# A change to a kernel

A Trainium2 kernel in Tile. Each change is traced through the code before it is run; then its result is given, and at the end why.

## The inputs

From the reference program:

~~~python
D_MODEL = 1024
BATCH = 1
SEQ = 256
DEPTH = 4
N_MIXERS = 3
N_A = (DEPTH + 2) // N_MIXERS
N_B = (DEPTH + 1) // N_MIXERS
N_C = DEPTH // N_MIXERS
DA_HEADS = 8
DA_HEAD_DIM = 64
DA_QK = 2 * DA_HEADS * DA_HEAD_DIM
DA_V = DA_HEADS * 2 * DA_HEAD_DIM
HG_EXPAND = 128
HG_HEADS = D_MODEL // HG_EXPAND
HG_KDIM = HG_EXPAND
HG_VDIM = D_MODEL // HG_HEADS
HG_FDIM = HG_HEADS * HG_KDIM
HG_CHUNK = 64
SW_Q_HEADS = 16
SW_KV_HEADS = 2
SW_HEAD_DIM = 64
SW_GROUP = SW_Q_HEADS // SW_KV_HEADS
SW_WINDOW = 128
SW_IN = SW_Q_HEADS * SW_HEAD_DIM + 2 * SW_KV_HEADS * SW_HEAD_DIM
N_BUCKETS = 32
MAX_DISTANCE = 128
N_BIAS_HEADS = 16
BLOCK = 128
D_FF = 4 * D_MODEL
PLE_DIM = 256
ALPHA = (2 * DEPTH) ** 0.25
BETA = (8 * DEPTH) ** -0.25
LN_EPS = 1e-5
RMS_EPS = 1e-6
kernel_name = "hybrid_diffattn_hgrn2_swa_sink_trunk"
_drawn_inputs = setup_inputs
def setup_inputs(seed: int = 0) -> dict:
    key = jax.random.key(seed)
    ks = jax.random.split(key, 24)
    f32 = jnp.float32
    D = D_MODEL
    def nrm(k, shape, scale):
        return jax.random.normal(k, shape, f32) * scale
    return {
        "x": nrm(ks[0], (BATCH, SEQ, D), 1.0),
        "p": nrm(ks[1], (DEPTH, BATCH, SEQ, PLE_DIM), 1.0),
        "rel_bias": nrm(ks[2], (N_BUCKETS, N_BIAS_HEADS), 0.5),
        "hg_lower_bound": nrm(ks[3], (DEPTH, HG_FDIM), 0.1),
        "da_w_in": nrm(ks[4], (N_A, D, 2 * DA_QK + DA_V), D ** -0.5),
        "da_lambda": nrm(ks[5], (N_A, 4, DA_HEAD_DIM), 0.1),
        "da_subln": 1.0 + nrm(ks[6], (N_A, 2 * DA_HEAD_DIM), 0.02),
        "da_w_out": nrm(ks[7], (N_A, DA_V, D), DA_V ** -0.5 * BETA),
        "hg_w_in": nrm(ks[8], (N_B, D, 2 * HG_FDIM + 2 * D), D ** -0.5),
        "hg_gnorm": 1.0 + nrm(ks[9], (N_B, HG_VDIM), 0.02),
        "hg_w_out": nrm(ks[10], (N_B, D, D), D ** -0.5 * BETA),
        "sw_w_in": nrm(ks[11], (N_C, D, SW_IN), D ** -0.5),
        "sw_sinks": nrm(ks[12], (N_C, SW_Q_HEADS), 0.5),
        "sw_w_out": nrm(ks[13], (N_C, SW_Q_HEADS * SW_HEAD_DIM, D), (SW_Q_HEADS * SW_HEAD_DIM) ** -0.5 * BETA),
        "ln_g": 1.0 + nrm(ks[14], (DEPTH, 2, D), 0.02),
        "ln_b": nrm(ks[15], (DEPTH, 2, D), 0.02),
        "w_up": nrm(ks[16], (DEPTH, D, D_FF), D ** -0.5),
        "w_down": nrm(ks[17], (DEPTH, D_FF, D), D_FF ** -0.5 * BETA),
        "w_ple": nrm(ks[18], (DEPTH, PLE_DIM, D), PLE_DIM ** -0.5 * 0.5),
        "w_ple_gate": nrm(ks[19], (DEPTH, D, D), D ** -0.5),
    }
def setup_inputs(seed=0):
    import zlib
    import numpy as np
    out = dict(_drawn_inputs(seed))
    spreads = {}
    factors = {'hg_lower_bound': 8.0, 'da_subln': 8.0, 'hg_gnorm': 21.524, 'sw_sinks': 8.0}
    for name, (base, spread) in spreads.items():
        noise = np.random.default_rng([zlib.crc32(name.encode()), seed]).standard_normal(out[name].shape)
        drawn = base * np.exp(spread * noise) if base else spread * noise
        out[name] = jnp.asarray(drawn.astype(out[name].dtype))
    for name, factor in factors.items():
        out[name] = (out[name] * factor).astype(out[name].dtype)
    return out
~~~

## The kernel

This version passes the check below. Parts that the changes do not touch are left out, as marked.

~~~python
import math
import numpy as np
import concourse.bass as bass
from concourse import mybir
from concourse.masks import make_identity
F32 = mybir.dt.float32
F32R = mybir.dt.float32r
BF16 = mybir.dt.bfloat16
U8 = mybir.dt.uint8
AF = mybir.ActivationFunctionType
ALU = mybir.AluOpType
PSUM = bass.MemoryType.PSUM
DRAM = bass.MemoryType.DRAM
P = 128
D = 1024
S = 256
KT = D // P
DEPTH = 4
ALPHA = (2 * DEPTH) ** 0.25
LN_EPS = 1e-5
RMS_EPS = 1e-6
NEG = -1.0e30
UL = 384
LEVELS = [1, 2, 4, 8, 16, 32, 64]
CH = 2048
HC = 1024
WBUF = 8
RBUF = 3
LS, LV, RV = 3, 2, 1
TAIL = 3
WARM = 11
NA = (2, 2, 3, 2)
def backward(ap):
    dims = [list(d) for d in ap.ap]
    step, n = dims[-1]
    dims[-1] = [-step, n]
    return bass.AP(ap.tensor, ap.offset + (n - 1) * step, dims)
class Weights:
    def __init__(self, tiles):
        self.tiles = tiles
    def sl(self, o, n):
        h, r = o // HC, o % HC
        return [t[h][:, r : r + n] for t in self.tiles]
class Tokens(list):
    def __init__(self, both):
        super().__init__([both[:, :, 0, :], both[:, :, 1, :]])
        self.both = both
class Trunk:
    def __init__(self, tc, ctx, ins, out):
# ... lines 50 to 59 left out
        self.cp = ec(tc.tile_pool(name="cp", bufs=1))
        self.wp = ec(tc.tile_pool(name="wp", bufs=1))
        self.hp = ec(tc.tile_pool(name="hp", bufs=1))
        self.sp = ec(tc.tile_pool(name="sp", bufs=4))
        self.ps = ec(tc.tile_pool(name="ps", bufs=4, space=PSUM))
        self.dr = ec(tc.tile_pool(name="dr", bufs=1, space=DRAM))
    def nm(self, s):
        self.n += 1
        return f"{s}_{self.n}"
    def mm_ps(self):
        return self.ps.tile([P, 512], F32, name=self.nm("mm"), tag="mm")
    def acc_ps(self):
        return self.ps.tile([P, 512], F32, name=self.nm("acc"), tag="acc")
    def push(self, gen):
        self.queue.append(gen)
        return gen
    def fill(self, us):
        while us > 0.05 and self.queue:
            try:
                us -= next(self.queue[0])
            except StopIteration:
                self.queue.pop(0)
    def fill_to(self, gen):
        while any(g is gen for g in self.queue):
            try:
                next(self.queue[0])
            except StopIteration:
                self.queue.pop(0)
    def fill_all(self):
        while self.queue:
            self.fill_to(self.queue[0])
    def split(self, hi, lo, src):
        return (
            self.nc.scalar.activation(hi, src, AF.Copy),
            self.nc.vector.tensor_tensor(lo, src, hi.bitcast(F32), op=ALU.subtract),
        )
    def mark(self, engine, r, lag):
        self.marks[engine].append((self.wpos + lag, r.ins.name))
    def behind(self, r, engine):
        for n, name in reversed(self.marks[engine]):
            if self.wpos > n:
                self.tc.add_manual_dep(
                    r.ins, name,
                    mybir.DependencyInfo(
                        mybir.DependencyClass.NoSync, mybir.DependencyReason.DATA
                    ),
                    reason="order",
                )
                break
    def raw(self, shape):
        return self.wp.tile(shape, F32, name=self.nm("wr"), tag="wr", bufs=RBUF)
    def preload(self, pieces=1):
        self.ahead.append(self.read_w(pieces))
    def load_w(self, pieces=1, begin=None):
        return self.ahead.pop(0) if self.ahead else self.read_w(pieces, begin)
    def read_w(self, pieces, begin=None):
        nc = self.nc
# ... lines 117 to 120 left out
        def load(o):
            if begin:
                begin(o // size)
            nc.sync.dma_start(raw[:, o : o + size], src[:, o : o + size])
# ... lines 125 to 128 left out
        for o in range(0, CH, HC):
            for t, tag in zip(tiles, ("wh", "wl")):
                t.append(self.wp.tile([P, HC], F32R, name=self.nm(tag), tag=tag, bufs=WBUF))
            step = min(self.step, CH // pieces)
            for r in range(0, HC, step):
                if begin:
                    load(o + r)
                a, b = self.split(
                    tiles[0][-1][:, r : r + step], tiles[1][-1][:, r : r + step],
                    raw[:, o + r : o + r + step],
# ... lines 139 to 142 left out
    def mm3(self, out, l, r, start, stop):
        mm = self.nc.tensor.matmul
        mm(out, l[0], r[0], start=start, stop=False)
        mm(out, l[0], r[1], start=False, stop=False)
        mm(out, l[1], r[0], start=False, stop=stop)
    def tokmm(self, out, hT, kts, blk, w, offs, start, stop, n=512):
        sl = slice(blk * P, blk * P + P)
        for i, kt in enumerate(kts):
            self.mm3(
                out, [x[:, kt, sl] for x in hT], w.sl(offs[i], n),
                start and i == 0, stop and i == len(kts) - 1,
            )
            yield 0.65 * n / 512
    def colmm(self, bank, hT, w, col, width):
        mm = self.nc.tensor.matmul
        ws = [w.sl(kt * width + col, P) for kt in range(KT)]
        for kt, (wh, _) in enumerate(ws):
            mm(bank, wh, hT.both[:, kt].rearrange("p a t -> p (a t)"), start=kt == 0, stop=False)
            yield 0.23
        for kt, (_, wl) in enumerate(ws):
            mm(bank[:, S:], wl, hT[0][:, kt, :], start=False, stop=kt == KT - 1)
            yield 0.12
    def join(self, out, bank, rev=False):
        x = self.wp.tile([P, S], F32, name=self.nm("cr"), tag="cr", bufs=2)
        self.nc.scalar.copy(x, bank[:, S:])
        views = [y.rearrange("p (b t) -> p b t", b=2) for y in (out, bank[:, :S], x)]
        if rev:
            views[1:] = [backward(y) for y in views[1:]]
        self.nc.vector.tensor_tensor(*views, op=ALU.add)
    def col2(self, hT, done):
        w = self.load_w()
        for c in range(2):
            ps = self.mm_ps()
            yield from self.colmm(ps, hT, w, c * P, 256)
            done(c, ps)
    def half(self, hT, evac):
        ws, ps = {}, {}
        for blk, c in ((0, 0), (0, 1), (1, 0), (1, 1)):
            if c not in ws:
                ws[c] = self.load_w()
            if c == 0:
                ps[blk] = self.mm_ps()
            yield from self.tokmm(
                ps[blk], hT, range(4 * c, 4 * c + 4), blk, ws[c],
                [512 * n for n in range(4)], c == 0, c == 1,
            )
            if c == 1:
                evac(blk, ps[blk])
    def first_half(self, evac, pool):
        ps = [self.mm_ps() for _ in range(2)]
        for c in range(2):
            w = self.load_w(4, lambda n: n % 2 or self.load_x(4 * c + n, pool))
            for n in range(4):
                kt = 4 * c + n
                wh, wl = w.sl(512 * n, 512)
                for m, (x, r) in enumerate(((0, wh), (1, wh), (0, wl))):
                    for blk in range(2):
                        self.nc.tensor.matmul(
                            ps[blk], self.hT[x][:, kt, blk * P : blk * P + P], r,
                            start=kt == 0 and m == 0, stop=kt == KT - 1 and m == 2,
# ... lines 203 to 206 left out
    def part(self, hT, w, c, blk, pieces):
        for ps, (o, n) in pieces:
            yield from self.tokmm(
                ps, hT, (2 * c, 2 * c + 1), blk, w, (o, 1024 + o), c == 0, c == 3, n=n
            )
    def new_hT(self):
        t = self.hp.tile([P, KT, 2, S], F32R, name=self.nm("hT"), tag="hT", bufs=2)
        return Tokens(t)
    def load_x(self, k, pool):
        xr = pool.tile([P, 2, S], F32, name=self.nm("qk"), tag="qk", bufs=4)
        self.nc.sync.dma_start(xr, self.ins["xT"][:, k : k + 2])
        self.split(self.hT[0][:, k : k + 2], self.hT[1][:, k : k + 2], xr)
    def setup(self):
        nc, cp = self.nc, self.cp
        self.hT = self.new_hT()
        z = self.wp.tile([P, 512], BF16, name="z", tag="cr", bufs=2)
        nc.vector.memset(z, 0.0)
        pz = self.acc_ps()
        for _ in range(WARM):
            nc.tensor.matmul(pz, z[:, :P], z, start=True, stop=True)
        self.ident = cp.tile([P, P], F32, name="ident")
        make_identity(nc, self.ident)
        self.mhalf = cp.tile([P, 4], F32, name="mhalf")
        nc.gpsimd.memset(self.mhalf, -0.5)
    def bias_rows(self, pool):
        nc, cp, ins = self.nc, self.cp, self.ins
        rb = cp.tile([32, 16], F32, name="rb")
        oh = pool.tile([32, UL], F32, name=self.nm("aT"), tag="aT", bufs=6)
        nc.sync.dma_start(rb, ins["rel_bias"])
        nc.sync.dma_start(oh, ins["onehot"])
        mk = pool.tile([16, 2, UL], F32, name=self.nm("e"), tag="e", bufs=2)
        nc.sync.dma_start(mk, ins["bmask"].rearrange("a i -> (a i)").partition_broadcast(16))
        yield
        pu = self.acc_ps()
        nc.tensor.matmul(pu[:16, :UL], rb, oh, start=True, stop=True)
        self.ud = []
        for a in range(2):
            u = pool.tile([16, UL], F32, name=self.nm("aT"), tag="aT", bufs=6)
# ... lines 245 to 247 left out
            d = self.dr.tile([16, UL], F32, name=f"ud{a}")
# ... lines 249 to 251 left out
    def setup3(self):
        self.h = [self.hp.tile([P, D], F32, name=f"h{b}") for b in range(2)]
        for b in range(2):
            self.nc.sync.dma_start(self.h[b], self.ins["x"][b * P : b * P + P, :])
    def bias_tile(self, pool):
        return pool.tile([P, 16, 256], F32, name=self.nm("bt"), tag="bt", bufs=1)
    def load_bias(self, bt, a, lo, hi):
        d = self.ud[a]
        src = bass.AP(d.tensor, d.offset + lo * UL, [[1, P], [UL, hi - lo], [1, 256]])
        self.nc.sync.dma_start(bt[:, lo:hi], src)
    def load_ln(self, i, j):
        g = self.hp.tile([P, D], F32, name=self.nm("lng"), tag="lng", bufs=1)
        b = self.hp.tile([P, D], F32, name=self.nm("lnb"), tag="lnb", bufs=1)
        self.nc.sync.dma_start(g, self.ins["ln_g"][i, j].partition_broadcast(P))
        self.nc.sync.dma_start(b, self.ins["ln_b"][i, j].partition_broadcast(P))
        return g, b
    def rpow(self, out, var, scale, eps):
        nc = self.nc
        n = var.shape[-1]
        t = self.sp.tile([P, n], F32, name=self.nm("rp"), tag=f"rp{n}")
        nc.vector.tensor_scalar(t, var, scale, eps, op0=ALU.mult, op1=ALU.add)
        nc.gpsimd.tensor_tensor(out, t, self.mhalf[:, :n], op=ALU.pow)
    def to_hT(self, src, blk, hT):
        nc = self.nc
        sl = slice(blk * P, blk * P + P)
        for hf in range(2):
            pt = self.mm_ps()
            for j in range(4):
                c = (hf * 4 + j) * P
                nc.tensor.transpose(pt[:, j * P : j * P + P], src[:, c : c + P], self.ident)
            ks = slice(hf * 4, hf * 4 + 4)
            pv = pt.rearrange("p (k t) -> p k t", k=4)
            self.split(hT[0][:, ks, sl], hT[1][:, ks, sl], pv)
    def layer_norm(self, blk, acc, gb):
        nc = self.nc
        h = self.h[blk]
        st = self.sp.tile([P, 2, 6], F32, name=self.nm("bs"), tag="bs")
# ... lines 289 to 292 left out
        mv = self.sp.tile([P, 2], F32, name=self.nm("mv"), tag="mv")
        nc.vector.bn_aggr(mv, st)
        rs = self.sp.tile([P, 1], F32, name=self.nm("rs"), tag="rs")
# ... lines 296 to 306 left out
    def scores(self, qs, ks):
        ps = [[self.acc_ps() for _ in range(2)] for _ in range(2)]
        sc = [
            [[ps[b][m][:, i * (P + P * b) : (i + 1) * (P + P * b)] for b in range(2)]
# ... lines 311 to 313 left out
        for b in range(2):
            for i in range(2):
                for m in range(2):
                    r = slice(64 * m, 64 * m + 64)
                    self.nc.tensor.matmul(
                        sc[i][m][b], qs[i][r, b * P : b * P + P], ks[i][r, 0 : b * P + P],
                        start=True, stop=True,
                    )
        return sc
    def out_begin(self, oT):
        self.wo, self.po, self.oT = [], {}, oT
    def out_part(self, c, blk):
        def gen():
            if c == 0:
                self.po[blk] = [self.mm_ps() for _ in range(2)]
            if blk == 0:
                self.wo.append(self.load_w())
            yield from self.part(
                self.oT, self.wo[c], c, blk, list(zip(self.po[blk], ((0, 512), (512, 512))))
            )
        return self.push(gen())
# ... lines 335 to 341 left out
        def norm1():
            self.layer_norm(1, self.po[1], gb)
            yield 0.0
# ... lines 345 to 352 left out
    def ple(self, i):
# ... lines 354 to 356 left out
        def gen(blk):
            if blk == 0:
                pr = self.raw([P, 2, S])
                nc.sync.dma_start(pr, self.ins["pT"][i])
                for t in ("prh", "prl"):
                    ph.append(
                        self.wp.tile([P, 2, S], F32R, name=self.nm(t), tag=t, bufs=1)
                    )
                self.split(ph[0], ph[1], pr)
                w.append(self.load_w())
            pp = self.hp.tile([P, D], F32, name=self.nm("pp"), tag=f"pp{blk}")
# ... lines 368 to 375 left out
    def ffn(self, i, last):
        nc, tc = self.nc, self.tc
        hT = self.hT
        NJ = 16
        with tc.tile_pool(name=f"fp{i}", bufs=4) as fp:
            pad = fp.tile([P, 96], F32, name=self.nm("pad"), tag="pad", bufs=1)
            nc.gpsimd.memset(pad[:, :1], 0.0)
            us = {}
            def new_u(j):
                us[j] = [
                    fp.tile([P, 2, S], F32R, name=self.nm(t), tag=t, bufs=TAIL + 2)
                    for t in ("uh", "ul")
                ]
            def relu2(ps, n):
                r = fp.tile([P, 512], F32, name=self.nm("r"), tag="r", bufs=2)[:, :n]
                x = nc.scalar.activation(r, ps, AF.Relu)
                x = nc.vector.tensor_tensor(r, r, r, op=ALU.mult)
                self.mark("v", x, RV)
                return r
            wa = {}
            def up_tok(js, blk):
# ... lines 397 to 402 left out
                kn = KT // len(js)
                for c, w in enumerate(wa[js]):
                    yield from self.tokmm(
                        ps[:, :n], hT, range(kn * c, kn * c + kn), blk, w,
# ... lines 407 to 409 left out
                def fin():
                    for i, j in enumerate(js):
                        pt = self.mm_ps()
                        for c in range(2):
                            o = (2 * i + c) * P
                            nc.tensor.transpose(
                                pt[:, c * P : c * P + P], r[:, o : o + P], self.ident
                            )
                        sl = slice(blk * P, blk * P + P)
                        pv = pt[:, :256].rearrange("p (k t) -> p k t", k=2)
                        self.split(us[j][0][:, :, sl], us[j][1][:, :, sl], pv)
                fins.append(fin)
            def up(j):
                r = fp.tile([P, 512], F32, name=self.nm("r"), tag="r", bufs=2)
                def done(c, ps):
                    self.join(r[:, c * S : c * S + S], ps)
                yield from self.col2(hT, done)
                nc.vector.scalar_tensor_tensor(r, r, 0.0, r, op0=ALU.max, op1=ALU.mult)
                new_u(j)
                self.split(us[j][0], us[j][1], r.rearrange("p (k t) -> p k t", k=2))
            fins = []
            na = NA[i]
# ... lines 432 to 443 left out
            self.fill_all()
            acc = [[self.acc_ps() for _ in range(2)] for _ in range(2)]
            def down(j, w, blk, hf):
                yield from self.tokmm(
                    acc[blk][hf], us[j], (0, 1), blk, w,
                    (hf * 512, 1024 + hf * 512), j == 0, j == NJ - 1,
                )
# ... lines 451 to 487 left out
            for blk in range(2):
# ... lines 489 to 504 left out
                for acc1, (o, n) in pieces:
                    s = slice(o, o + n)
                    sg = fp.tile([P, 512], F32, name=self.nm("sg"), tag="sg", bufs=2)[:, :n]
# ... lines 508 to 514 left out
    def finish_hT(self):
        self.fill(3.25)
        self.to_hT(self.h[1], 1, self.hT)
    def diff_attention(self, i):
# ... lines 519 to 523 left out
        with tc.tile_pool(name=f"ap{i}", bufs=2) as ap:
            hT = self.hT
            v = ap.tile([P, 2, D], F32, name=self.nm("v"), tag="v", bufs=1)
            def vhalf(hf):
                def evac(blk, ps):
                    nc.scalar.copy(v[:, blk, hf * 512 : hf * 512 + 512], ps)
                first = i == 0 and hf == 0
                return self.push(self.first_half(evac, ap) if first else self.half(hT, evac))
# ... lines 532 to 543 left out
            lamt = ap.tile([P, 4, 64], F32, name=self.nm("lam"), tag="lam", bufs=1)
# ... lines 545 to 547 left out
            sub = ap.tile([P, P], F32, name=self.nm("sub"), tag="sub", bufs=1)
            nc.sync.dma_start(sub, ins["da_subln"][j].partition_broadcast(P))
            ls = ap.tile([P, 2], F32, name=self.nm("ls"), tag="ls", bufs=1)
            lj = ap.tile([P, 64], F32, name=self.nm("lj"), tag="lj", bufs=1)
# ... lines 552 to 557 left out
            nlam = ap.tile([P, 1], F32, name=self.nm("nlam"), tag="nlam", bufs=1)
# ... lines 559 to 562 left out
            def qk_gen(hd):
                def done(c, ps):
                    if c == 0:
                        qks[hd] = ap.tile([P, 2, S], F32, name=self.nm("qk"), tag="qk", bufs=4)
                    self.join(qks[hd][:, c, :], ps, c == 0)
                return self.push(self.col2(hT, done))
            def soft2(hd):
                qk = [qks.pop(hd), qks.pop(hd + 1)]
                sc = self.scores([x[:, 0] for x in qk], [x[:, 1] for x in qk])
                for i in range(2):
                    soft(hd + i, sc[i])
            def soft(hd, sc):
                e = ap.tile([P, 2, 384], F32, name=self.nm("e"), tag="e", bufs=2)
                mx = self.sp.tile([P, 2, 2], F32, name=self.nm("mx"), tag="mx")
                sm = self.sp.tile([P, 2, 2], F32, name=self.nm("sm"), tag="sm")
                for b, s in enumerate(spans):
                    for m in range(2):
                        nc.vector.tensor_tensor_reduce(
# ... lines 581 to 585 left out
                for m in range(2):
                    for b, s in enumerate(spans):
                        x = nc.scalar.activation(
                            e[:, m, s], e[:, m, s], AF.Exp, bias=mx[:, b, m : m + 1],
# ... lines 590 to 592 left out
                rec = self.sp.tile([P, 2, 2], F32, name=self.nm("rec"), tag="rec", bufs=8)
                nc.vector.reciprocal(rec, sm)
                cf = self.sp.tile([P, 2], F32, name=self.nm("cf"), tag="cf")
                nc.vector.scalar_tensor_tensor(
                    cf, rec[:, :, 1], nlam, sm[:, :, 0], op0=ALU.mult, op1=ALU.mult
                )
                for b, s in enumerate(spans):
                    nc.vector.scalar_tensor_tensor(
                        e[:, 0, s], e[:, 1, s], cf[:, b : b + 1], e[:, 0, s],
# ... lines 602 to 604 left out
            def attT(hd):
                e = es.pop(hd)
                pt = self.mm_ps()
                for n in range(3):
                    s = slice(n * P, n * P + P)
                    nc.tensor.transpose(pt[:, s], e[:, 0, s], self.ident)
                aT = ap.tile([P, 384], F32, name=self.nm("aT"), tag="aT", bufs=6)
                nc.scalar.copy(aT, pt[:, :384])
                aTs[hd] = aT
            def pv(hd):
                aT, rec = aTs.pop(hd), recs.pop(hd)
                c = slice(hd * P, hd * P + P)
                po = self.acc_ps()
                mm = nc.tensor.matmul
                mm(po[:, 0:P], aT[:, 0:P], v[:, 0, c], start=True, stop=True)
                mm(po[:, P:S], aT[:, P:S], v[:, 0, c], start=True, stop=False)
                mm(po[:, P:S], aT[:, S:384], v[:, 1, c], start=False, stop=True)
                sq = self.sp.tile([P, 2], F32, name=self.nm("sq"), tag="sq")
                o = ap.tile([P, S], F32, name=self.nm("o"), tag="o", bufs=2)
# ... lines 624 to 629 left out
                rs = self.sp.tile([P, 2], F32, name=self.nm("rs2"), tag="rs2")
# ... lines 631 to 640 left out
            def outT(hd):
                o, pt = osb.pop(hd), pos.pop(hd)
                for b in range(2):
                    s = slice(b * P, b * P + P)
                    nc.tensor.transpose(pt[:, S + b * P : S + b * P + P], o[:, s], self.ident)
                self.split(
                    *(x[:, hd, :].rearrange("p (b t) -> p b t", b=2) for x in oT),
                    backward(pt[:, S:].rearrange("p (b t) -> p b t", b=2)),
                )
# ... lines 650 to 698 left out
    def swa(self, i):
# ... lines 700 to 702 left out
        with tc.tile_pool(name=f"ap{i}", bufs=2) as ap:
# ... lines 704 to 708 left out
            kv = ap.tile([P, 2, S], F32, name=self.nm("kv"), tag="kv", bufs=1)
            v = ap.tile([P, 2, P], F32, name=self.nm("v"), tag="v", bufs=1)
            def kv_done(c, ps):
                self.join(kv[:, c, :], ps)
# ... lines 713 to 715 left out
            sk = ap.tile([P, 16], F32, name=self.nm("sk"), tag="sk", bufs=1)
            nc.sync.dma_start(sk, ins["sw_sinks"][0].partition_broadcast(P))
            sk8 = ap.tile([P, 16], F32, name=self.nm("sk8"), tag="sk8", bufs=1)
            nc.vector.tensor_scalar(sk8, sk, 8.0, None, op0=ALU.mult)
            qs, es, aTs = {}, {}, {}
            def q_gen(c):
                def done(n, ps):
                    q = ap.tile([P, S], F32, name=self.nm("q"), tag="q", bufs=6)
                    self.join(q, ps, True)
                    qs[2 * c + n] = q
                return self.push(self.col2(hT, done))
            def soft2(a):
                sc = self.scores([qs.pop(a), qs.pop(a + 1)], [kv[:, 0]] * 2)
                for i in range(2):
                    soft(a + i, sc[i])
            def soft(a, sc):
                e = ap.tile([P, 2, 384], F32, name=self.nm("e"), tag="e", bufs=4)
                mx = self.sp.tile([P, 2, 2], F32, name=self.nm("mx"), tag="mx")
                sm = self.sp.tile([P, 2, 2], F32, name=self.nm("sm"), tag="sm")
# ... lines 735 to 747 left out
                se = self.sp.tile([P, 2, 2], F32, name=self.nm("se"), tag="se")
                nc.vector.tensor_tensor(se, mx, skb[1], op=ALU.add)
                for g in range(2):
                    for b, s in enumerate(spans):
                        nc.scalar.activation(
                            e[:, g, s], e[:, g, s], AF.Exp, bias=mx[:, b, g : g + 1],
                            scale=0.125, accum_out=sm[:, b, g : g + 1],
                        )
                self.mark("s", nc.scalar.activation(se, se, AF.Exp), LS)
                nc.vector.tensor_tensor(sm, sm, se, op=ALU.add)
                nc.vector.reciprocal(sm, sm)
                for g in range(2):
                    for b, s in enumerate(spans):
                        nc.vector.tensor_scalar(
                            e[:, g, s], e[:, g, s], sm[:, b, g : g + 1], None, op0=ALU.mult
                        )
                es[a] = e
            def attT(a):
                e = es.pop(a)
                aTs[a] = []
                for g in range(2):
                    pt = self.acc_ps()
                    for n in range(3):
                        s = slice(n * P, n * P + P)
                        nc.tensor.transpose(pt[:, s], e[:, g, s], self.ident)
                    t = ap.tile([P, 384], F32, name=self.nm("aT"), tag=f"aT{g}", bufs=3)
                    nc.scalar.copy(t, pt[:, :384])
                    aTs[a].append(t)
            def pv(a):
                aT = aTs.pop(a)
                po = self.acc_ps()
                mm = nc.tensor.matmul
                rs = [slice(64 * g, 64 * g + 64) for g in range(2)]
                for r, t in zip(rs, aT):
                    mm(po[r, 0:P], v[:, 0, r], t[:, 0:P], start=True, stop=True)
                for r, t in zip(rs, aT):
                    mm(po[r, P:S], v[:, 0, r], t[:, P:S], start=True, stop=False)
                for r, t in zip(rs, aT):
                    mm(po[r, P:S], v[:, 1, r], t[:, S:384], start=False, stop=True)
                self.split(
                    *(x[:, a, :].rearrange("p (b t) -> p b t", b=2) for x in oT),
                    backward(po[:, :S].rearrange("p (b t) -> p b t", b=2)),
                )
            gens = [q_gen(c) for c in range(4)]
            self.fill_to(kvg)
            self.fill(2.6)
            pt = self.acc_ps()
            for b in range(2):
                s = slice(b * P, b * P + P)
                nc.tensor.transpose(pt[:, s], kv[:, 1, s], self.ident)
            nc.scalar.copy(v.rearrange("p a t -> p (a t)"), pt[:, :S])
            def pv2(a):
                pv(a)
                pv(a + 1)
            def attT2(a):
                attT(a)
                attT(a + 1)
            for a in range(0, 8, 2):
                self.fill_to(gens[a // 2])
                self.fill(1.3)
                if a > 2:
                    pv2(a - 4)
                if a == 6:
                    self.out_begin(oT)
                    for c, blk in ((0, 0), (1, 0), (0, 1)):
                        self.out_part(c, blk)
                soft2(a)
                self.fill(3.25)
                if a > 0:
                    attT2(a - 2)
            self.fill(1.3)
            pv2(4)
            self.fill(1.95)
            attT2(6)
            self.out_part(2, 0)
            self.fill(2.6)
            pv2(6)
            self.fill_all()
            self.out_part(3, 0)
            self.out_end(i, (1, 2, 3))
    def hgrn2(self, i):
        nc, tc, ins = self.nc, self.tc, self.ins
        with tc.tile_pool(name=f"ap{i}", bufs=2) as ap:
            hT = self.hT
            v = ap.tile([P, 2, D], F32, name=self.nm("v"), tag="v", bufs=1)
            sg = ap.tile([P, 2, D], F32, name=self.nm("sgt"), tag="sgt", bufs=1)
            def ihalf(hf):
                def evac(blk, ps):
                    nc.scalar.copy(v[:, blk, hf * 512 : hf * 512 + 512], ps)
                return self.push(self.half(hT, evac))
            i0 = ihalf(0)
            self.finish_hT()
            hl = ap.tile([P, DEPTH, KT], F32, name=self.nm("hl"), tag="hl", bufs=1)
            nc.sync.dma_start(hl, ins["hg_lb"])
            hm = ap.tile([P, KT], F32, name=self.nm("hm"), tag="hm", bufs=1)
            nc.vector.tensor_tensor(hm, hl[:, 0, :], hl[:, 1, :], op=ALU.max)
            for d in range(2, DEPTH):
                nc.vector.tensor_tensor(hm, hm, hl[:, d, :], op=ALU.max)
            for d in range(DEPTH):
                nc.vector.tensor_tensor(hl[:, d, :], hl[:, d, :], hm, op=ALU.subtract)
            nc.scalar.activation(hl, hl, AF.Exp)
            nc.vector.tensor_tensor(hm, hl[:, 0, :], hl[:, 1, :], op=ALU.add)
            for d in range(2, DEPTH):
                nc.vector.tensor_tensor(hm, hm, hl[:, d, :], op=ALU.add)
            nc.vector.reciprocal(hm, hm)
            lb = ap.tile([P, KT], F32, name=self.nm("lb"), tag="lb", bufs=1)
            ol = ap.tile([P, KT], F32, name=self.nm("ol"), tag="ol", bufs=1)
            for d in range(1, i + 1):
                if d == 1:
                    nc.vector.tensor_tensor(lb, hl[:, d, :], hm, op=ALU.mult)
                else:
                    nc.vector.tensor_tensor(ol, hl[:, d, :], hm, op=ALU.mult)
                    nc.vector.tensor_tensor(lb, lb, ol, op=ALU.add)
            nc.vector.tensor_scalar(ol, lb, -1.0, 1.0, op0=ALU.mult, op1=ALU.add)
            gn = ap.tile([P, P], F32, name=self.nm("gn"), tag="gn", bufs=1)
            nc.sync.dma_start(gn, ins["hg_gnorm"][0].partition_broadcast(P))
            NL = len(LEVELS)
            lmask = ap.tile([P, NL, 256], U8, name=self.nm("lm"), tag="lm", bufs=1)
            lmf = self.raw([P, NL, 64])
            nc.sync.dma_start(lmf, ins["lmask"])
            nc.gpsimd.tensor_copy(
                lmask.rearrange("p l (n t) -> p l n t", n=4),
                lmf.unsqueeze(2).to_broadcast([P, NL, 4, 64]),
            )
            odd = ap.tile([P, 64], F32, name=self.nm("odd"), tag="odd", bufs=1)
            nc.sync.dma_start(odd, ins["lmask"][:, 0])
            even = self.ident.rearrange("p (n two) -> p n two", two=2)[:, :, 0]
            oT = self.new_hT()
            def ghalf(hf):
                def evac(blk, ps):
                    t = sg[:, blk, hf * 512 : hf * 512 + 512]
                    nc.scalar.activation(t, ps, AF.Sigmoid)
                    nc.vector.tensor_tensor(t, t, ps, op=ALU.mult)
                    t3 = t.rearrange("p (a d) -> p a d", a=4)
                    nc.vector.tensor_tensor(
                        t3, t3, gn.unsqueeze(1).to_broadcast([P, 4, P]), op=ALU.mult
                    )
                return self.push(self.half(hT, evac))
            qt, Qt, Kt, Ft, At, Xt, ot, Ct, Tt = {}, {}, {}, {}, {}, {}, {}, {}, {}
            def qf_gen(pr):
                qt[pr] = ap.tile([P, 2, S], F32, name=self.nm("hq"), tag="hq")
                Ft[pr] = ap.tile([P, 2, S], F32, name=self.nm("f"), tag="f")
                for a in range(2):
                    hd = 2 * pr + a
                    def done(c, ps):
                        x = ap.tile([P, S], F32, name=self.nm("sig"), tag="sig", bufs=3)
                        self.join(x, ps)
                        if c == 0:
                            y = ap.tile([P, S], F32, name=self.nm("sig"), tag="sig", bufs=3)
                            nc.scalar.activation(y, x, AF.Sigmoid)
                            nc.vector.tensor_tensor(qt[pr][:, a, :], x, y, op=ALU.mult)
                        else:
                            nc.scalar.activation(x, x, AF.Sigmoid)
                            nc.vector.tensor_scalar(
                                Ft[pr][:, a, :], x, ol[:, hd : hd + 1], lb[:, hd : hd + 1],
                                op0=ALU.mult, op1=ALU.add,
                            )
                    yield from self.col2(hT, done)
                Qt[pr] = ap.tile([P, 2, S], F32, name=self.nm("QP"), tag="QP")
                Kt[pr] = ap.tile([P, 2, S], F32, name=self.nm("KS"), tag="KS")
                nc.vector.tensor_scalar(Kt[pr], Ft[pr], -1.0, 1.0, op0=ALU.mult, op1=ALU.add)
                nc.vector.tensor_tensor(Qt[pr], qt[pr], Ft[pr], op=ALU.mult)
                fv = Ft[pr].rearrange("p a (n two) -> p a n two", two=2)
                Qa = Qt[pr].rearrange("p a (n two) -> p a n two", two=2)
                nc.vector.tensor_tensor(
                    Qa[:, :, :, 1], Qa[:, :, :, 1], fv[:, :, :, 0], op=ALU.mult
                )
                Tt[pr] = ap.tile([P, S], F32, name=self.nm("T"), tag="T1", bufs=1)
                nc.vector.tensor_tensor(
                    Tt[pr].rearrange("p (a n) -> p a n", a=2),
                    fv[:, :, :, 0], fv[:, :, :, 1], op=ALU.mult,
                )
                Ct[pr] = C = ap.tile([P, 4, 2, 64], F32, name=self.nm("QC"), tag="QC", bufs=1)
                nc.scalar.copy(
                    C[:, :, 0], qt[pr].rearrange("p a (b n two) -> p (a b) n two", b=2, two=2)[..., 1]
                )
                for n in range(2):
                    nc.scalar.copy(
                        C[:, :, 1].rearrange("p x (n two) -> p x n two", two=2)[..., n],
                        Qt[pr].rearrange("p a (b n x) -> p (a b) n x", b=2, x=4)[..., 2 + n],
                    )
            def decay(pr):
                q, QP, KS, f = qt.pop(pr), Qt.pop(pr), Kt.pop(pr), Ft.pop(pr)
                C, T = Ct.pop(pr), Tt.pop(pr)
                A = ap.tile([P, 4, P], F32, name=self.nm("A"), tag="A", bufs=3)
                A2 = A.rearrange("p a (n two) -> p a n two", two=2)
                def products(x):
                    ps = self.acc_ps()
                    for n in range(4):
                        a, b = n // 2, n % 2
                        r = x(a, b, n)
                        w = r.shape[-1]
                        nc.tensor.matmul(
                            ps[:, n * w : n * w + w], KS[:, a, b * P : b * P + P], r,
                            start=True, stop=True,
                        )
                    return ps
                def grow(x, h, T, half):
                    v = x.rearrange("p a (n two h) -> p (a n) two h", two=2, h=h)[:, :, half, :]
                    t = T.rearrange("p (n two) -> p n two", two=2)
                    nc.vector.tensor_tensor(
                        v, v, t[:, :, 1 - half : 2 - half].to_broadcast([P, 256 // h, h]),
                        op=ALU.mult,
                    )
                qe = q.rearrange("p a (b n two) -> p a b n two", b=2, two=2)[..., 0]
                pd = products(lambda a, b, n: qe[:, a, b])
                grow(KS, 1, f.rearrange("p a t -> p (a t)"), 0)
                nc.vector.tensor_tensor(
                    A2[..., 0], pd[:, :256].rearrange("p (a n) -> p a n", a=4),
                    even.unsqueeze(1).to_broadcast([P, 4, 64]), op=ALU.mult,
                )
                self.fill(1.3)
                pd = products(lambda a, b, n: C[:, n].rearrange("p x n -> p (x n)"))
                grow(KS, 2, T, 0)
                grow(QP, 2, T, 1)
                Tv = T.rearrange("p (n two) -> p n two", two=2)
                T2 = ap.tile([P, P], F32, name=self.nm("T"), tag="T2", bufs=1)
                nc.vector.tensor_tensor(T2, Tv[:, :, 0], Tv[:, :, 1], op=ALU.mult)
                T = T2
                pv = pd.rearrange("p (a x n) -> p a x n", a=4, x=2)
                nc.vector.tensor_tensor(
                    A2[..., 1], pv[:, :, 0], odd.unsqueeze(1).to_broadcast([P, 4, 64]), op=ALU.mult,
                )
                for n in range(2):
                    nc.vector.copy_predicated(
                        A.rearrange("p a (n x) -> p a n x", x=4)[..., 2 + n],
                        lmask[:, 1, :].rearrange("p (a n two) -> p a n two", a=4, two=2)[..., n],
                        pv[:, :, 1].rearrange("p a (n two) -> p a n two", two=2)[..., n],
                    )
                self.fill(1.3)
                for lv, h in list(enumerate(LEVELS))[2:]:
                    runs = [(0, 32), (64, 96)] if h == 32 else [(0, 64 if h == 64 else P)]
                    pl = self.acc_ps()
                    Qr = QP.rearrange("p a (n two h) -> p a n two h", two=2, h=h)
                    for a in range(2):
                        for b in range(2):
                            n = 2 * a + b
                            g = 64 // h // len(runs)
                            w = 64 // len(runs)
                            for r, (lo, hi) in enumerate(runs):
                                o = n * 64 + r * w
                                n0 = (b * len(runs) + r) * g
                                nc.tensor.matmul(
                                    pl[lo:hi, o : o + w],
                                    KS[:, a, b * P + lo : b * P + hi],
                                    Qr[:, a, n0 : n0 + g, 1, :],
                                    start=True, stop=True,
                                )
                    n2 = 512 // (2 * h)
                    Tv = T.rearrange("p (n two) -> p n two", two=2)
                    Qa = QP.rearrange("p a (n two h) -> p (a n) two h", two=2, h=h)
                    Ka = KS.rearrange("p a (n two h) -> p (a n) two h", two=2, h=h)
                    nc.vector.tensor_tensor(
                        Ka[:, :, 0, :], Ka[:, :, 0, :],
                        Tv[:, :, 1:2].to_broadcast([P, n2, h]), op=ALU.mult,
                    )
                    nc.vector.tensor_tensor(
                        Qa[:, :, 1, :], Qa[:, :, 1, :],
                        Tv[:, :, 0:1].to_broadcast([P, n2, h]), op=ALU.mult,
                    )
                    if h < 64:
                        T2 = ap.tile([P, n2], F32, name=self.nm("T"), tag=f"T{h}", bufs=1)
                        nc.vector.tensor_tensor(T2, Tv[:, :, 0], Tv[:, :, 1], op=ALU.mult)
                        T = T2
                    Av = A.rearrange("p a (n two h) -> p a n two h", two=2, h=h)[:, :, :, 1, :]
                    pv4 = pl[:, :256].rearrange("p (a n h) -> p a n h", a=4, h=h)
                    mk4 = lmask[:, lv, :].rearrange("p (a n h) -> p a n h", a=4, h=h)
                    for r, (lo, hi) in enumerate(runs):
                        x = slice(r, r + 1) if len(runs) > 1 else slice(None)
                        nc.vector.copy_predicated(
                            Av[lo:hi, :, x].rearrange("p a n h -> p (a n) h"),
                            mk4[lo:hi, :, x].rearrange("p a n h -> p (a n) h"),
                            pv4[lo:hi, :, x].rearrange("p a n h -> p (a n) h"),
                        )
                    self.fill(1.3)
                px = self.acc_ps()
                for a in range(2):
                    nc.tensor.matmul(
                        px[:, a * P : a * P + P], KS[:, a, 0:P], QP[:, a, P:S], start=True, stop=True
                    )
                AX = ap.tile([P, 2, P], F32, name=self.nm("AX"), tag="AX", bufs=3)
                nc.scalar.copy(AX.rearrange("p a t -> p (a t)"), px[:, :S])
                At[pr], Xt[pr] = A, AX
            def pv(pr):
                A, AX = At.pop(pr), Xt.pop(pr)
                po = self.acc_ps()
                mm = nc.tensor.matmul
                for a in range(2):
                    c = slice((2 * pr + a) * P, (2 * pr + a) * P + P)
                    o0 = po[:, 2 * a * P : 2 * a * P + P]
                    o1 = po[:, (2 * a + 1) * P : (2 * a + 1) * P + P]
                    mm(o0, A[:, 2 * a, :], v[:, 0, c], start=True, stop=True)
                    mm(o1, AX[:, a, :], v[:, 0, c], start=True, stop=False)
                    mm(o1, A[:, 2 * a + 1, :], v[:, 1, c], start=False, stop=True)
                o = ap.tile([P, 4, P], F32, name=self.nm("o"), tag="o")
                sq = self.sp.tile([P, 4], F32, name=self.nm("sq4"), tag="sq4")
                for n in range(4):
                    nc.scalar.activation(
                        o[:, n, :], po[:, n * P : n * P + P], AF.Square, accum_out=sq[:, n : n + 1]
                    )
                rs = self.sp.tile([P, 4], F32, name=self.nm("rs4"), tag="rs4")
                self.rpow(rs, sq, 1.0 / P, RMS_EPS)
                ot[pr] = (o, po, rs)
            def norm(pr):
                o, po, rs = ot[pr]
                for a in range(2):
                    c = slice((2 * pr + a) * P, (2 * pr + a) * P + P)
                    for b in range(2):
                        n = 2 * a + b
                        nc.vector.scalar_tensor_tensor(
                            o[:, n, :], po[:, n * P : n * P + P], rs[:, n : n + 1], sg[:, b, c],
                            op0=ALU.mult, op1=ALU.mult,
                        )
            def outT(pr):
                o, _, _ = ot.pop(pr)
                pt = self.acc_ps()
                for n in range(4):
                    nc.tensor.transpose(pt[:, n * P : n * P + P], o[:, n, :], self.ident)
                ks = slice(2 * pr, 2 * pr + 2)
                self.split(oT[0][:, ks, :], oT[1][:, ks, :], pt.rearrange("p (k t) -> p k t", k=2))
            g0 = ghalf(0)
            qf = [self.push(qf_gen(pr)) for pr in range(4)]
            i1 = ihalf(1)
            g1 = ghalf(1)
            self.fill_to(qf[0])
            self.fill(1.63)
            for pr in range(4):
                if pr < 3:
                    self.fill_to(qf[pr])
                    self.fill(1.96)
                decay(pr)
                if pr < 2:
                    self.fill(0.65)
                    pv(pr)
                    norm(pr)
                    self.fill(3.9)
                    outT(pr)
# ... lines 1085 to 1102 left out
    def run(self, depth=DEPTH):
        self.setup()
        for i in range(depth):
            self.step = 512
            (self.diff_attention, self.hgrn2, self.swa)[i % 3](i)
            self.step = HC
            self.ffn(i, i == depth - 1)
def build(tc, ins, out, depth=DEPTH):
    from contextlib import ExitStack
    with ExitStack() as ctx:
        Trunk(tc, ctx, ins, out).run(depth)
def _cols(w, cols):
    return w[:, cols].reshape(KT, P, len(cols)).transpose(1, 0, 2).reshape(P, -1)
def _half(w):
    t = w.reshape(2, 4, P, 512).transpose(0, 2, 1, 3).reshape(2, P, CH)
    return [t[0], t[1]]
def _rows(w):
    t = w.reshape(-1, 2, P, D).transpose(0, 2, 1, 3).reshape(-1, P, CH)
    return [x for x in t]
def _ffn_chunks(up, down, gate, na):
    def upc(j):
        return _cols(up, np.arange(256 * j, 256 * j + 256))
# ... lines 1125 to 1135 left out
def pack(inputs, depth=DEPTH):
# ... lines 1137 to 1150 left out
            def qf(hd):
                return _cols(w, np.concatenate([hd * 128 + r128, 1024 + hd * 128 + r128]))
# ... lines 1153 to 1180 left out
    lm = np.zeros((P, len(LEVELS), 64), np.float32)
    for lv, h in enumerate(LEVELS):
        t = np.arange(P)
        tr = t[(t // h) % 2 == 1]
# ... lines 1185 to 1205 left out
def kernel(**inputs):
# ... lines 1207 to 1212 left out
    for name, arr in packed.items():
        arrays[f"in_{name}_dram"] = arr
        aps[name] = nc.dram_tensor(
            f"in_{name}_dram", arr.shape, mybir.dt.from_np(arr.dtype), kind="ExternalInput"
        ).ap()
    out = nc.dram_tensor("out_0_dram", (1, S, D), F32, kind="ExternalOutput").ap()
# ... lines 1219 to 1223 left out
~~~

## The check

Each version is built for the chip and then run in the instruction-level simulator with its race detector on. The run must end, and the outputs must be finite and agree with the reference within bounds. A version can fail by a data race, a semaphore race, a deadlock, NaN or inf, wrong values, a read of memory that it has not written, or a refusal by the build. The simulator fills memory that was never written with NaN and refuses most reads of bytes that still belong to an earlier tile. Tile gives a tile its slot at its first write; tiles of one tag take their slots in the order in which the code first writes them, while other ready work may be reordered; a deadlock over slots is found when the kernel is built.

## Change 1, to the kernel above

~~~diff
--- before.py
+++ after.py
@@ -872,6 +872,8 @@
             odd = ap.tile([P, 64], F32, name=self.nm("odd"), tag="odd", bufs=1)
             nc.sync.dma_start(odd, ins["lmask"][:, 0])
             even = self.ident.rearrange("p (n two) -> p n two", two=2)[:, :, 0]
+            ones = ap.tile([P, P], F32R, name=self.nm("ones"), tag="ones", bufs=1)
+            nc.gpsimd.memset(ones.bitcast(F32), 1.0)
             oT = self.new_hT()
             def ghalf(hf):
                 def evac(blk, ps):
@@ -883,7 +885,7 @@
                         t3, t3, gn.unsqueeze(1).to_broadcast([P, 4, P]), op=ALU.mult
                     )
                 return self.push(self.half(hT, evac))
-            qt, Qt, Kt, Ft, At, Xt, ot, Ct, Tt = {}, {}, {}, {}, {}, {}, {}, {}, {}
+            qt, Qt, Kt, Ft, At, Xt, ot, Ct, Tt, Dt = ({} for _ in range(10))
             def qf_gen(pr):
                 qt[pr] = ap.tile([P, 2, S], F32, name=self.nm("hq"), tag="hq")
                 Ft[pr] = ap.tile([P, 2, S], F32, name=self.nm("f"), tag="f")
@@ -912,6 +914,21 @@
                 nc.vector.tensor_tensor(
                     Qa[:, :, :, 1], Qa[:, :, :, 1], fv[:, :, :, 0], op=ALU.mult
                 )
+                d, dh, dl = [
+                    ap.tile([P, S], t, name=self.nm("d"), tag=f"d{n}", bufs=1)
+                    for n, t in enumerate((F32, F32R, F32R))
+                ]
+                nc.vector.tensor_tensor(
+                    d.rearrange("p (x n) -> p x n", x=2),
+                    *(y.rearrange("p a (n two) -> p a n two", two=2)[..., 0]
+                      for y in (Kt[pr], qt[pr])), op=ALU.mult,
+                )
+                self.split(dh, dl, d)
+                Dt[pr] = (dh, dl)
+                Kv = Kt[pr].rearrange("p a (n two) -> p a n two", two=2)
+                nc.vector.tensor_tensor(
+                    Kv[:, :, :, 0], Kv[:, :, :, 0], fv[:, :, :, 1], op=ALU.mult
+                )
                 Tt[pr] = ap.tile([P, S], F32, name=self.nm("T"), tag="T1", bufs=1)
                 nc.vector.tensor_tensor(
                     Tt[pr].rearrange("p (a n) -> p a n", a=2),
@@ -949,14 +966,13 @@
                         v, v, t[:, :, 1 - half : 2 - half].to_broadcast([P, 256 // h, h]),
                         op=ALU.mult,
                     )
-                qe = q.rearrange("p a (b n two) -> p a b n two", b=2, two=2)[..., 0]
-                pd = products(lambda a, b, n: qe[:, a, b])
-                grow(KS, 1, f.rearrange("p a t -> p (a t)"), 0)
+                pd = self.acc_ps()[:, :256]
+                for n, x in enumerate(Dt.pop(pr)):
+                    nc.tensor.matmul(pd, ones, x, start=n == 0, stop=n == 1)
                 nc.vector.tensor_tensor(
-                    A2[..., 0], pd[:, :256].rearrange("p (a n) -> p a n", a=4),
+                    A2[..., 0], pd.rearrange("p (a n) -> p a n", a=4),
                     even.unsqueeze(1).to_broadcast([P, 4, 64]), op=ALU.mult,
                 )
-                self.fill(1.3)
                 pd = products(lambda a, b, n: C[:, n].rearrange("p x n -> p (x n)"))
                 grow(KS, 2, T, 0)
                 grow(QP, 2, T, 1)
~~~

### Trace

1. The diff, hunk by hunk.
- Hunk 1 adds the tile `ones` [P, P] F32R, tag "ones", bufs=1, in `ap`, filled by a GpSimd memset through an F32 view.
- Hunk 2 adds the dict `Dt`, making ten dicts.
- Hunk 3, in `qf_gen`, adds `d`, `dh`, `dl`, each [P, 256] of 4-byte elements, tags d0, d1, d2, bufs=1. It adds a product K*q at even columns, a split, and an in-place multiply of the even columns of `Kt[pr]`.
- Hunk 4, in `decay`, replaces four [128x128]x[128x64] products and `grow(KS, 1, ...)` by two matmuls of `ones` with `dh` and `dl` into 256 columns of one acc bank. It also drops one `self.fill(1.3)`.

2. Arithmetic of the diagonal. The old code computed sum over d of K[d,s]*q[d,t] for even t and kept only s = t through `even`, whose entry [p, n] is ident[p, 2n]. The new `pd[p, x]` is the sum over d of `d[d, x]`, the same on every partition p. Column x = a*128 + n, with n from 0 to 127 counting even tokens. Seen as (4, 64), column 0 is a=0, b=0, token 0; column 64 is a=0, b=1, token 128; column 255 is a=1, token 254. The old layout was `n * w` with n = 2a + b and w = 64, so the columns agree. Multiplying by `even` leaves the same diagonal.

3. Does `d` read K before it is scaled? The order is `Kt[pr]` = 1 - f, then the `d` product, then `Kv[:, :, :, 0]` times `fv[:, :, :, 1]`. `grow(x, 1, f, 0)` multiplied column 2n by `t[:, :, 1:2]`, which is f at 2n+1. The new multiply does exactly that, once, and the old call is gone. `C` and `Tt` do not read `Kt`. The C product in `decay` therefore meets the same KS as before. Values stand.

4. Operands. `d.rearrange("p (x n) -> p x n", x=2)` is [P, 2, 128], and both inputs are [P, 2, 128] with step 2, all SBUF on partition 0. `self.split(dh, dl, d)` passes whole tiles, in the same form as `self.split(ph[0], ph[1], pr)`. Each matmul takes F32R stationary [128, 128] and F32R moving [128, 256] into F32 PSUM. That is 1024 bytes, inside one 2 KiB bank. `start=n == 0` clears the bits and `stop=n == 1` ends the group, so the second matmul adds. `ones` is written by GpSimd through `bitcast(F32)`, and SBUF is legal there. Whether a builder check demands an F32R-typed producer is not stated by the Trainium skill; 1.0 itself loses nothing by rounding. This point stays open and carries no verdict.

5. Lifetime of dh and dl with one slot. `fill_to(qf[0])` ends generator 0. The fills of 1.63 and 1.96 then put 3.59 us into generator 1, whose yields total 4 * (8*0.23 + 8*0.12) = 11.2 us. `decay(0)` pops `Dt` and issues its two matmuls before any fill. For pr=1, generator 2 stands near 6.7 us at the start of `decay(1)`, again short of its tail. For pr=2, generator 3 stands near 9.8 us plus overshoot, perhaps close to the end. Could its tail, traced ahead of `decay(2)`, deadlock? The first write of dh(3) would wait for the matmul of `decay(2)`, which needs only dh(2), dl(2), `ones` and an acc slot. None of these depends on generator 3, so the ready matmul can be placed first. No cycle shows in the printed lines.

6. The removed `fill(1.3)`. It carries no wait; it only shifts queue work. `fill_to(qf[pr])` still guards pr < 3. For pr 0 and 1, `pv` reads v columns below 512, written by `i0`, which precedes `qf[0]` in the queue. The driver's closing part for pr 2 and 3 (lines 1085 to 1102) is left out and is not guessed at.

7. Space. The change adds 512 + 3*1024 = 3584 bytes per partition and removes no tag. The visible tiles are added up in bytes per partition, small ones padded to 32.
- wp: wr 3*8192 = 24576; wh and wl 2*8*4096 = 65536; cr 2048; prh and prl 4096. Sum 96256.
- hp: h0 and h1 8192; hT 2*16384 = 32768; lng and lnb 8192; pp0 and pp1 8192. Sum 57344.
- cp: ident 512, mhalf 32, rb 64. Sum 608.
- sp with four slots: rp1, rp2, rp4 384; bs 256; mv, rs, mx, sm, cf, sq, rs2, se, sq4, rs4 1280; rec 256. Sum 2176.

These pools are opened in `__init__` and stay open. Their subtotal is 156384.

8. The `ap` pool of `hgrn2` before the change.
- v 8192, sgt 8192, hl 128, hm, lb, ol 96, gn 512, lm 1792, odd 256: 19168.
- hq 4096, f 4096, sig 3072, QP 4096, KS 4096: 19456, running 38624.
- T1 1024, QC 2048, A 3*2048 = 6144, AX 3072, o 4096: 16384, running 55008.
- T2 512, T4 256, T8 128, T16 64, T32 32: 992, running 56000.

Before the change the total is 156384 + 56000 = 212384. The Trainium skill's SBUF page gives 224 KiB active less 16 KiB of DMA descriptor scratch, about 208 KiB, which is 212992 bytes. The earlier version fits with 608 bytes to spare.

9. After the change the total is 212384 + 3584 = 215968 bytes, 2976 above 212992. Can any of it be shared? The tags "ones", d0, d1 and d2 are new, so each takes its own slot. All `hgrn2` tiles live in one `with` block, and no other tag was dropped or shrunk: A, QC and T1 keep their sizes. Left-out lines can only add tiles. Might the small-tile padding be overcounted? All `sp` and `cp` tiles together are 2784 bytes, ident included, so even dropping them entirely leaves 213184, still above the limit. The pool does not fit.

10. Weighing. The arithmetic, layout, write order and PSUM group of the new diagonal hold, and no slot cycle appears. The space total exceeds the usable partition on every schedule, and the build meets that before any instruction runs. The residual doubt is the exact reserve, which the page gives as approximate, and the producer question of step 4 would also fall at the build. The forecast is a refusal for lack of SBUF space in the `ap` pool of `hgrn2`.

Verdict before the run: the build refuses it (chance of passing: 8 in 100).

### Result

The version was refused by the build.

~~~text
ValueError: Not enough space for pool "ap1" with 58.1875 kb per partition, max_allocated=0 in MemoryType.SB. There was 55.125 kb per partition left
  Pool allocated at kernel.py:830
  line 1236, in kernel: build(tc, aps, out[0])
  line 1128, in build: with ExitStack() as ctx:
~~~

## Trying a fix

Step 9 found it: "ap1" asks 58.1875 kb, its 56000 + 3584 bytes, and 55.125 kb are left, so 3136 bytes must go. With `qe` and `grow(KS, 1, ...)` gone, `decay` never reads `q` or `f`; one slot each for tags "hq" and "f" returns 4096.

~~~diff
--- before.py
+++ after.py
@@ -888,6 +888,6 @@
             qt, Qt, Kt, Ft, At, Xt, ot, Ct, Tt, Dt = ({} for _ in range(10))
             def qf_gen(pr):
-                qt[pr] = ap.tile([P, 2, S], F32, name=self.nm("hq"), tag="hq")
-                Ft[pr] = ap.tile([P, 2, S], F32, name=self.nm("f"), tag="f")
+                qt[pr] = ap.tile([P, 2, S], F32, name=self.nm("hq"), tag="hq", bufs=1)
+                Ft[pr] = ap.tile([P, 2, S], F32, name=self.nm("f"), tag="f", bufs=1)
                 for a in range(2):
                     hd = 2 * pr + a
~~~

The pool falls to 55488 bytes against 56448 left. The next `qt` and `Ft` now wait for the tail of the previous `qf_gen`, whose C and T1 writes may wait for an earlier `decay`. That `decay` needs nothing from the later generator, so no slot cycle shows. What stays open is whether the build accepts `ones`, written through an F32 view, as an F32R operand; the space fault hid any such refusal. Chance of passing: 80 in 100.

The patched version passed the check.

The run confirms that the pool now fits and that neither the single slots nor the F32 view of `ones` fails the check; the patched version was not run on a chip. The patch cures the fault for the check. It gives up the overlap of the next `qt` and `Ft` writes with the previous tail's reads. Writing `d` into the T1 tile first would save 1024 bytes, too few even with one of the two edits.

## Why change 1 failed

The rule comes from the message: a pool must fit in the bytes left per partition. The code gives the accounting, tile bytes times `bufs` summed over tags, and it matches the message to the byte. Before the change the pool fitted with 448 bytes spare. The second slots became dispensable because the diagonal product and the first K scaling moved into `qf_gen`; dropping the pops of `qt` and `Ft` alone would free no space.

On a chip. The build refuses this version, so no program exists and nothing reaches a chip.

The trace in hindsight. The forecast was right. Steps 7 to 9 decided it, and step 8's `ap` total of 56000 bytes is exact. Step 8 is false in "608 bytes to spare": the message leaves 56448 bytes, so 448. Step 9 is false in "2976 above 212992": the excess is 3136. The 160-byte difference lies outside `ap`, in left-out tiles, in the rounding of small tiles or in the reserve; the message does not say which. The open producer question of step 4 is settled for the check: the patched version keeps the `ones` memset through `bitcast(F32)`. The removed fill and the single-slot `dh` and `dl` of steps 5 and 6 also stand in the patched version, which shows no deadlock; step 6 leaves the closing driver lines unread.

To carry over. When a change adds tagged tiles to a pool inside a nearly full SBUF, sum every tag as bytes times `bufs` and compare with the room left. When a rewrite ends a tile's later reads, its second slot may no longer be needed.
